# A change to a kernel

A Trainium2 kernel in raw Bass. Each change is traced through the code before it is run; then its result is given, and at the end why.

## The inputs

From the reference program:

~~~python
D_MODEL = 1024
BATCH = 1
SEQ = 512
DEPTH = 2
DEC_BATCH = 8
DEC_SEQ = 16
PAST_LEN = 512
CHUNK = 64
MIX_WIDTH = D_MODEL
RET_HEADS = 4
RET_HEAD_DIM = 64
RET_WIDTH = RET_HEADS * RET_HEAD_DIM
FOX_HEADS = 8
FOX_HEAD_DIM = 64
FOX_WIDTH = FOX_HEADS * FOX_HEAD_DIM
CONV_DIM = MIX_WIDTH - RET_WIDTH - FOX_WIDTH
CONV_W = 3
FFN_CONV_W = 3
D_FF = 256 * ((8 * D_MODEL // 3 + 255) // 256)
FOX_QBLOCK = 128
ROPE_BASE = 10000.0
NORM_EPS = 1e-6
PROJ_SIZES = (RET_WIDTH,) * 4 + (FOX_WIDTH,) * 3 + (FOX_HEADS,) + (CONV_DIM,) * 3
PROJ_DIM = sum(PROJ_SIZES)
kernel_name = "hybrid_streaming_retention_fox_conv"
_drawn_inputs = setup_inputs
def setup_inputs(seed: int = 0) -> dict:
    key = jax.random.key(seed)
    ks = jax.random.split(key, 24)
    f32 = jnp.float32
    nrm = lambda k, shape, sc: jax.random.normal(k, shape, f32) * sc
    return {
        "x_prompt": nrm(ks[0], (BATCH, SEQ, D_MODEL), 1.0),
        "x_sample": nrm(ks[1], (DEC_BATCH, DEC_SEQ, D_MODEL), 1.0),
        "cache_fox_k": nrm(ks[2], (DEPTH, DEC_BATCH, PAST_LEN, FOX_HEADS, FOX_HEAD_DIM), 1.0),
        "cache_fox_v": nrm(ks[3], (DEPTH, DEC_BATCH, PAST_LEN, FOX_HEADS, FOX_HEAD_DIM), 1.0),
        "cache_fox_logf": jax.nn.log_sigmoid(jax.random.uniform(ks[4], (DEPTH, DEC_BATCH, PAST_LEN, FOX_HEADS), f32, 1.0, 6.0)),
        "state_ret": nrm(ks[5], (DEPTH, DEC_BATCH, RET_HEADS, RET_HEAD_DIM, RET_HEAD_DIM), 0.3),
        "state_conv": nrm(ks[6], (DEPTH, DEC_BATCH, CONV_W - 1, CONV_DIM), 1.0),
        "state_ffn_conv": nrm(ks[7], (DEPTH, DEC_BATCH, FFN_CONV_W - 1, D_FF), 1.0),
        "norm_mix": 1.0 + nrm(ks[8], (DEPTH, D_MODEL), 0.02),
        "w_in": nrm(ks[9], (DEPTH, D_MODEL, PROJ_DIM), D_MODEL ** -0.5),
        "ret_gn_gain": 1.0 + nrm(ks[10], (DEPTH, RET_WIDTH), 0.02),
        "fox_q_gain": 1.0 + nrm(ks[11], (DEPTH, FOX_HEADS, FOX_HEAD_DIM), 0.02),
        "fox_k_gain": 1.0 + nrm(ks[12], (DEPTH, FOX_HEADS, FOX_HEAD_DIM), 0.02),
        "fox_f_bias": jax.random.uniform(ks[13], (DEPTH, FOX_HEADS), f32, 1.0, 6.0),
        "conv_w": nrm(ks[14], (DEPTH, CONV_W, CONV_DIM), CONV_W ** -0.5),
        "w_out": nrm(ks[15], (DEPTH, MIX_WIDTH, D_MODEL), MIX_WIDTH ** -0.5),
        "norm_ffn": 1.0 + nrm(ks[16], (DEPTH, D_MODEL), 0.02),
        "w_gate": nrm(ks[17], (DEPTH, D_MODEL, D_FF), D_MODEL ** -0.5),
        "w_up": nrm(ks[18], (DEPTH, D_MODEL, D_FF), D_MODEL ** -0.5),
        "ffn_conv_w": nrm(ks[19], (DEPTH, FFN_CONV_W, D_FF), FFN_CONV_W ** -0.5),
        "w_down": nrm(ks[20], (DEPTH, D_FF, D_MODEL), D_FF ** -0.5),
    }
def setup_inputs(seed=0):
    import zlib
    import numpy as np
    out = dict(_drawn_inputs(seed))
    spreads = {}
    factors = {'ret_gn_gain': 6.532, 'fox_q_gain': 8.0, 'fox_k_gain': 2.873}
    for name, (base, spread) in spreads.items():
        noise = np.random.default_rng([zlib.crc32(name.encode()), seed]).standard_normal(out[name].shape)
        drawn = base * np.exp(spread * noise) if base else spread * noise
        out[name] = __import__('jax').numpy.asarray(drawn.astype(out[name].dtype))
    for name, factor in factors.items():
        out[name] = (out[name] * factor).astype(out[name].dtype)
    return out
~~~

## The kernel

This version passes the check below. Parts that the changes do not touch are left out, as marked.

~~~python
from contextlib import ExitStack
import numpy as np
import concourse.bass as bass
from concourse import mybir
F32 = mybir.dt.float32
F32R = mybir.dt.float32r
BF16 = mybir.dt.bfloat16
ACT = mybir.ActivationFunctionType
ALU = mybir.AluOpType
X = mybir.AxisListType.X
P = 128
D = 1024
KT = D // P
SEQ, NB, NS, PAST = 512, 8, 16, 512
NTOK = SEQ + NB * NS
TT = NTOK // P
TP = SEQ // P
TS = TP
DEPTH = 2
RH, HD, FH = 4, 64, 8
RW, FW, CW = RH * HD, FH * HD, 256
# ... lines 22 to 37 left out
SLABS = G0 + 4 + 6 * (PAIRS - 1) + 2
LOOP0 = G0 + 4
DLAST = SLABS - 2
EV = 16
EV_LAST = LOOP0 + EV * (PAIRS - 1)
EVENTS = EV_LAST + 2
# ... lines 44 to 50 stand in the diff
NCONST = _at
def tables():
    p = np.arange(P)
    gamma = 1.0 - 2.0 ** (-5.0 - np.arange(RH))
    c = np.zeros((P, NCONST), np.float32)
    def put(name, a):
        o, n = CONST[name]
        c[:, o:o + n] = np.asarray(a).reshape(P, n)
    put("ident", np.eye(P))
    pos = np.stack([t * P + p for t in range(TP)] + [PAST + p % NS], 1)
    inv = np.float32(10000.0) ** (-np.arange(HD // 2, dtype=np.float32) / (HD // 2))
    ang = (pos.astype(np.float32)[:, :, None] * inv[None, None, :].astype(np.float32)).astype(np.float64)
    put("cs", np.stack([np.cos(ang), np.sin(ang)], 2))
    left = np.stack([SEQ - 1 - (t * P + p) for t in range(TP)] + [NS - 1 - p % NS], 1)
    put("kdec", gamma[None, None, :] ** left[:, :, None] * HD ** -0.5)
    par = p // HD
    put("qdec", np.stack([gamma[2 * hp + par][:, None] ** (p[None, :] % NS + 1) for hp in range(2)], 1))
    put("g16", np.stack([gamma[2 * hp + par] ** NS for hp in range(2)], 1))
    put("tri", (np.arange(896)[None, :] - 384) >= p[:, None])
# ... lines 70 to 90 left out
class Banks:
# ... lines 92 to 100 left out
    def loop(self, times, jobs):
        per = [0] * 8
        for _, bank in jobs:
            per[bank] += 1
        self.per = per
        for key, bank in jobs:
# ... lines 107 to 110 left out
    def count(self, key, l, it):
        bank, before, per = self.jobs[key]
        v = l * self.n[bank] + (before + 1)
        return v if per is None else v + it * per[bank]
    def bank(self, key):
        return self.jobs[key][0]
# ... lines 117 to 132 left out
TURN_BANKS = {"rt": (5, 5, 6, 6, 7), "qT": (7, 7, 2, 2, 1), "kT": (0, 5, 6, 0, 5)}
# ... lines 134 to 181 left out
def plan_banks(banks):
# ... lines 183 to 219 left out
    turns("kT")
    j("cs", 6)
    j("cc", 0)
# ... lines 223 to 256 left out
def build(nc, a):
    with ExitStack() as ctx:
# ... lines 259 to 262 left out
        bank = [ctx.enter_context(nc.psum_tensor(f"bank{i}", [P, 512], F32)) for i in range(8)]
        B = Banks([sem(f"full{i}") for i in range(8)], [sem(f"free{i}") for i in range(8)])
# ... lines 265 to 267 left out
        top = [base]
        def at(name, shape, dt, offset):
            n = size[dt]
            for s in shape[1:]:
                n *= s
            return nc.alloc_sbuf_tensor_at(name, shape, dt, offset=offset), offset + (n + 31) // 32 * 32
        def own(name, shape, dt=F32):
            t, top[0] = at(name, shape, dt, top[0])
            return t
        def region(*groups):
            start, ends, out = top[0], [], []
            for g in groups:
                o = start
                for name, shape, dt in g:
                    t, o = at(name, shape, dt, o)
                    out.append(t)
# ... lines 284 to 289 stand in the diff
            return const[:, o:o + n]
        maskb = own("maskb", [P, (2 + NB) * P], BF16)
        raw = own("raw", [P, SLOTS, 1024])
        whi = own("whi", [P, SLOTS, 1024], F32R)
        wlo = own("wlo", [P, SLOTS, 1024], F32R)
        x = own("x", [P, TT, D])
# ... lines 296 to 303 left out
        lfx = own("lfx", [P, TP, 104])
# ... lines 305 to 312 left out
        (fqg, fkg, gng, t2f, qbd) = region(
# ... lines 314 to 316 left out
        (gains, os_, ncc) = region(
            [("gains", [P, D], F32)],
            [("os", [P, 4, P], F32), ("ncc", [P, PAST], F32R)])
        (eb, wfl) = region([("eb", [P, 2, P], F32R)], [("wfl", [P, KT, 2, FH], F32R)])
        (fqT, fkT, fv, h11, h12, guhi, gulo, gact, t2h, t2l, s1, s2) = region(
            [("fqT", [P, 4, NTOK], F32), ("fkT", [P, 4, NTOK], F32), ("fv", [P, TT, FW], F32)],
            [("h11", [P, 4, HALF], F32), ("h12", [P, 4, HALF], F32)],
# ... lines 324 to 334 stand in the diff
            [("rows", [NTAP, CW + DFF], F32)],
            [("gpad", [P, 2, PADDED], F32), ("gu", [P, 2, NTOK], F32), ("gap", [P, 512], F32),
             ("lrows", [NLAST, CW + DFF], F32), ("t4l", [P, 4, HALF], F32R), ("s3", [P, 512], F32), ("s4", [P, 512], F32)],
            [("by_gpad", [P, 2, PADDED], F32), ("by_gu", [P, 2, NTOK], F32), ("by_gap", [P, 512], F32),
# ... lines 339 to 345 stand in the diff
            [("flr", [2 * FH, NTOK], F32)],
# ... lines 347 to 354 stand in the diff
            [("tA", [P, 2, 512], F32), ("n2", [P, 2, 512], F32), ("n1", [P, 512], F32)],
            [("ptr", [P, 2, 2, 512], F32), ("rso", [P, 2 * P], F32),
             ("qw", [P, 2, P], F32)],
            [("pf", [P, 3, 2, 512], F32)],
            [("k0", [P, 2, PAST], F32)],
            [("ps", [P, 2, 640], F32), ("pTs", [P, 2, 640], F32), ("ob", [P, 2, P], F32)])
        def key_home(n, p_):
            return kT[:, p_, :] if n > 0 else k0[:, p_, :] if p_ < 2 else kT[:, p_ - 2, :]
        oc = ccs
        kcache = (kb, kbo)
        sums = {"S1": s1, "S2": s2, "S3": s3, "S4": s4}
        t_full = {"T1": h11, "T2": t2f, "T3": h12, "T4": h21}
        t_hi_lo = {"B11": (hhi[:, 0:4, 0:HALF], hlo[:, 0:4, 0:HALF]), "B21": (hhi[:, 4:8, 0:HALF], hlo[:, 4:8, 0:HALF]),
                   "B22": (hhi[:, 4:8, HALF:], hlo[:, 4:8, HALF:]), "T1": (t1h, t1l), "T2": (t2h, t2l),
                   "T3": (t3h, t3l), "T4": (t4h, t4l)}
# ... lines 370 to 523 left out
        def apart(eng):
            eng.sem_inc(parted, 1)
# ... lines 526 to 530 left out
        def _(sp):
# ... lines 532 to 584 left out
            for l in range(DEPTH):
# ... lines 586 to 588 left out
                sp.dma_start(rows[0:16, 0:CW], one("state_conv").rearrange("o b w c -> (o b w) c")).then_inc(rows_in, 16)
                sp.dma_start(rows[0:16, CW:], one("state_ffn_conv").rearrange("o b w c -> (o b w) c")).then_inc(rows_in, 16)
                sp.dma_start(rows[16:19, 0:CW], one("conv_w").rearrange("o w c -> (o w) c")).then_inc(rows_in, 16)
                sp.dma_start(rows[16:19, CW:], one("ffn_conv_w").rearrange("o w c -> (o w) c")).then_inc(rows_in, 16)
# ... lines 593 to 597 left out
                sp.dma_start(decp[:, :, :], a["c_decay"][:, 0:RH * P]).then_inc(dec_in, 16)
                sp.dma_start(decq[:, :, :], a["c_decay"][:, 2 * RH * P:]).then_inc(dec_in, 16)
                sp.dma_start(decs[:, :, :], a["c_decay"][:, RH * P:2 * RH * P]).then_inc(dec_in, 16)
# ... lines 601 to 627 left out
                sp.dma_start(a["p_fox_logf"][bass.ds(l, 1)].rearrange("o b (t p) h -> p (o b t) h", p=P),
                             lf[:, 0:TP, :]).then_inc(stores, 16)
# ... lines 630 to 641 left out
                sp.dma_start(a["p_fox_v"][bass.ds(l, 1)].rearrange("o b (t p) h d -> p (o b t) (h d)", p=P),
                             fv[:, 0:TP, :]).then_inc(stores, 16)
# ... lines 644 to 671 left out
                def ffn_loads(it, further):
# ... lines 673 to 676 left out
                    if further:
                        wait_lo(sp, 15, l, it)
                        apart(sp)
# ... lines 680 to 686 left out
                apart(sp)
# ... lines 688 to 693 left out
                if l + 1 < DEPTH:
                    B.wait_full(sp, ("g", "loop", "a4"), l, PAIRS - 2)
                    apart(sp)
                    wait_lo(sp, 15, l, PAIRS - 2)
                    apart(sp)
                    first_loads(l + 1, l + 1)
                for g in range(2, 6):
                    B.wait_taken(sp, ("last", g), l)
                    apart(sp)
                sp.wait_ge(gu_ready, l * PAIRS + PAIRS)
                apart(sp)
                for k_, (p_, s_), c0, c1 in ((0, ("p_conv", "s_conv"), 0, CW), (1, ("p_ffn", "s_ffn"), CW, CW + DFF)):
                    sp.dma_start(a[p_][bass.ds(l, 1)].rearrange("o b w c -> (o b w) c"), lrows[0:2, c0:c1]).then_inc(stores, 16)
                    sp.dma_start(a[s_][bass.ds(l, 1)].rearrange("o b w c -> (o b w) c"), lrows[2:18, c0:c1]).then_inc(stores, 16)
                if l + 1 < DEPTH:
# ... lines 709 to 711 left out
                    apart(sp)
            for t in range(TT):
                sp.wait_ge(x_done, 2 * TT * DEPTH + TT + t + 1)
                dst = a["y_prompt"][0, t * P:(t + 1) * P, :] if t < TP else a["y_sample"].rearrange("b s d -> (b s) d")
# ... lines 716 to 721 left out
        def _(pool):
# ... lines 723 to 727 left out
            pool.memset(lfx[:, :, :], 0.0)
# ... lines 729 to 735 left out
            def norm(which, l):
                for t in range(TT):
                    pool.wait_ge(sumsq, l * (2 * TT) + which * TT + t + 1)
                    apart(pool)
                    rsqrt(SS + t, VAR + t, RS + t, 1, 1.0 / D, rstd)
            for l in range(DEPTH):
# ... lines 742 to 744 left out
                apart(pool)
                pool.tensor_scalar(fqg[:, :], fqg[:, :], HD ** -0.5, None, ALU.mult)
                for t in range(TT):
# ... lines 748 to 750 left out
                    pool.tensor_tensor(kw[:, t, :].rearrange("p (h d) -> p h d", h=RH),
                                       n2[:, t % 2, 256:512].rearrange("p (h d) -> p h d", h=RH),
                                       K("kdec").rearrange("p (t h) -> p t h", t=TT)[:, t, :].unsqueeze(2).to_broadcast([P, RH, HD]),
# ... lines 754 to 759 left out
                apart(pool)
                rsqrt(GV, GQ, GR, TT * RH, 1.0 / HD, gn_r)
                for t in range(TT):
                    pool.wait_ge(fss, l * (2 * TT) + t + 1)
                    apart(pool)
                    rsqrt(FSS[0] + 8 * t, FVAR[0] + 8 * t, FRS[0] + 8 * t, FH, 1.0 / HD, frs)
                pool.wait_ge(lc_in, l * 64 + 64)
# ... lines 767 to 772 stand in the diff
                    apart(pool)
                    rsqrt(FSS[1] + 8 * t, FVAR[1] + 8 * t, FRS[1] + 8 * t, FH, 1.0 / HD, frs)
                pool.wait_ge(nc_ready, l + 1)
                B.wait_taken(pool, "taps", l)
                apart(pool)
                pool.memset(upad[:, :, 0:2], 0.0)
                for ft in range(2):
                    pool.tensor_copy(upad[:, ft, 2 + SEQ:].rearrange("p (b s) -> p b s", b=NB)[:, :, 0:2],
# ... lines 781 to 783 left out
                apart(pool)
                for ft in range(2):
                    pool.tensor_copy(last[:, ft, 0:2], upad[:, ft, SEQ:SEQ + 2])
                    pool.tensor_copy(last[:, ft, 2:18].rearrange("p (b w) -> p b w", b=NB),
                                     upad[:, ft, 2 + SEQ:].rearrange("p (b s) -> p b s", b=NB)[:, :, NS:NS + 2])
                pool.drain().then_inc(u_last, 1)
                def queries(b, u):
# ... lines 791 to 795 left out
                    pool.tensor_tensor(eb[:, u, :], K("e0"), K("bsel")[:, b:b + 1].to_broadcast([P, P]), ALU.mult)
# ... lines 797 to 799 left out
                apart(pool)
# ... lines 801 to 803 left out
                apart(pool)
                for b in range(NB):
                    if b >= 2:
                        B.wait_full(pool, ("ss", b - 2), l)
                        apart(pool)
# ... lines 809 to 811 left out
                apart(pool)
                pool.memset(gpad[:, :, 0:2], 0.0)
                def ffn_pads(c):
                    for f in range(2):
                        tp = taps[:, bass.ds(c + f, 1), :] if not isinstance(c, int) else taps[:, c + f:c + f + 1, :]
                        pool.tensor_copy(gpad[:, f, 2 + SEQ:].rearrange("p (b s) -> p b s", b=NB)[:, :, 0:2],
# ... lines 818 to 820 left out
                def ffn_last(c):
                    for f in range(2):
                        lp = last[:, bass.ds(c + f, 1), :] if not isinstance(c, int) else last[:, c + f:c + f + 1, :]
                        pool.tensor_copy(lp[:, 0, 0:2], gpad[:, f, SEQ:SEQ + 2])
                        pool.tensor_copy(lp[:, 0, 2:18].rearrange("p (b w) -> p b w", b=NB),
                                         gpad[:, f, 2 + SEQ:].rearrange("p (b s) -> p b s", b=NB)[:, :, NS:NS + 2])
                    pool.drain().then_inc(glast, 1)
                def weight_sums(kind, it, before):
                    other = "u" if kind == "g" else "g"
                    for j in range(2):
                        wait_loaded_loop(pool, (0 if kind == "g" else 4) + j, l, it)
                        apart(pool)
                    for name, out, x_, y_, op in (("S1", s1, quarter(kind, "A21"), quarter(kind, "A22"), ALU.add),
                                                  ("S2", s2, by_k(s1[:, :]), quarter(kind, "A11"), ALU.subtract),
                                                  ("S3", s3, quarter(kind, "A11"), quarter(kind, "A21"), ALU.subtract),
                                                  ("S4", s4, quarter(kind, "A12"), by_k(s2[:, :]), ALU.subtract)):
                        if before is not None:
                            wait_lo(pool, wino_event(other, dict(WINO_SUMS)[name]), l, before)
                            apart(pool)
# ... lines 840 to 845 left out
                apart(pool)
                ffn_last(2)
                def ffn_side(it, further):
                    pool.wait_ge(gconv, it * 2 + (l * (2 * PAIRS) + 2))
                    apart(pool)
# ... lines 851 to 853 left out
                    apart(pool)
# ... lines 855 to 861 left out
        def _(act):
# ... lines 863 to 937 left out
            for l in range(DEPTH):
# ... lines 939 to 954 left out
                def silu_tile(t):
# ... lines 956 to 958 left out
                    act.activation(rv[:, t, :], bk[:, 0:256], ACT.Copy).then_inc(B.free[B.bank(("c", 1, t))], 1)
# ... lines 960 to 981 left out
                act.activation(gnsq[:, :, :], gnd[:, :, :], ACT.Square).then_inc(gn_sq, 1)
# ... lines 983 to 1000 left out
                B.wait_full(act, "cs", l)
                act.activation(ncp[0:104, :], bank[B.bank("cs")][0:104, :], ACT.Copy, scale=-1.0).then_inc(nct_ready, 1)
                B.wait_full(act, "cc", l)
                bk = bank[B.bank("cc")]
                act.activation(ncc[0:64, :], bk[0:64, :], ACT.Copy, scale=-1.0)
                act.activation(nct[64:128, :], bk[64:128, :], ACT.Copy, scale=-1.0).then_inc(nct_ready, 1)
# ... lines 1007 to 1135 left out
                def pair(it, further, first=False):
# ... lines 1137 to 1142 left out
                    act.activation(guhi[:, :, :], gu[:, :, :], ACT.Copy).then_inc(gu_hi, 1)
# ... lines 1144 to 1186 left out
                act.activation(guhi[:, 0, :], gu[:, 0, :], ACT.Copy).then_inc(gu_hi_end, 1)
                act.wait_ge(gu_done, l * PAIRS + PAIRS)
                act.activation(guhi[:, 1, :], gu[:, 1, :], ACT.Copy).then_inc(gu_hi_end, 1)
                for g in range(6):
                    B.wait_full(act, ("last", g), l)
                    act.activation(lrows[:, g * 512:(g + 1) * 512], bank[B.bank(("last", g))][0:NLAST, :],
                                   ACT.Copy).then_inc(B.free[B.bank(("last", g))], 1)
        @block.vector
        def _(dve):
            split_to = [0]
            def split(n, l):
                dve.wait_ge(hi_split, nth(n, l))
                if n in (FL, FL + 1):
                    dve.tensor_tensor(forget_part(n, 1), forget_raw(n), forget_part(n, 0).bitcast(F32),
                                      ALU.subtract).then_inc(lo_split, 1)
                    return
                s_, w_ = slot(n), width(n)
                dve.tensor_tensor(wlo[:, s_, 0:w_], raw[:, s_, 0:w_], whi[:, s_, 0:w_].bitcast(F32),
                                  ALU.subtract).then_inc(lo_split, 1)
# ... lines 1206 to 1209 left out
            def part_lo(kind, i, l, it):
# ... lines 1211 to 1214 left out
                dve.tensor_tensor(by_k(part(False, s_)), src, by_k(part(True, s_).bitcast(F32)),
                                  ALU.subtract).then_inc(lo_split, 1)
            def down_lo(c, l, it):
                dve.wait_ge(hi_split, event(7 + c, l, it))
                dve.tensor_tensor(wlo[:, c, :], raw[:, slot(LOOP0 + 2 + c), :], whi[:, c, :].bitcast(F32),
                                  ALU.subtract).then_inc(lo_split, 1)
            def lo(out, full_, hi):
                return dve.tensor_tensor(out, full_, hi.bitcast(F32), ALU.subtract)
            def norm(which, l, splits, before=lambda t: None):
                def remainder(t):
                    for g in range(2):
                        key = ("hT", which, t, g)
                        dve.wait_ge(h_hi, l * (4 * TT) + which * (2 * TT) + 2 * t + g + 1)
                        lo(hlo[:, 4 * g:4 * g + 4, t * P:(t + 1) * P],
                           bank[B.bank(key)][:, :].rearrange("p (k n) -> p k n", k=4),
                           hhi[:, 4 * g:4 * g + 4, t * P:(t + 1) * P]).then_inc(B.free[B.bank(key)], 1)
                for t in range(TT + 1):
                    if which == 0 or t != TP - 1:
# ... lines 1233 to 1244 left out
                    if which == 1 and t == TP - 1:
# ... lines 1246 to 1259 left out
            ident = K("ident")
            dve.tensor_tensor(small[:, 536:544], ident[:, 0:8], ident[:, 32:40], ALU.add)
            for r0 in (64, 96):
                dve.drain()
                dve.tensor_tensor(small[:, 536:544], small[:, 536:544], ident[:, r0:r0 + 8], ALU.add)
            dve.drain()
            dve.tensor_copy(sel[:, :, :], small[:, 536:544].unsqueeze(2).to_broadcast([P, FH, P])).then_inc(sel_ready, 1)
            for l in range(DEPTH):
                split_to[0] = 0
                def complete_last(t):
                    for t_ in (0, 1) if t == 0 else range(t + 1, min(t + 2, TT)):
                        add_last(t_, l - 1)
                if l == 0:
                    norm(0, l, {0: 0, 1: 2})
                else:
# ... lines 1275 to 1280 stand in the diff
                    dve.drain()
                    B.wait_full(dve, key, l)
                    bk = bank[B.bank(key)]
                    xh = bk[:, :].rearrange("p (h s d) -> p h s d", h=8, s=2)
                    ta = tA[:, 0, :]
                    tb = tA[:, 1, :].rearrange("p (h s d) -> p h s d", h=8, s=2)
                    cos = cs[:, t, 0, :].unsqueeze(1)
                    sin = cs[:, t, 1, :].unsqueeze(1)
# ... lines 1289 to 1299 left out
                    dve.tensor_tensor(nv[:, :, 0, :], tav[:, :, 0, :], tb[:, :, 0, :], ALU.subtract)
# ... lines 1301 to 1310 left out
                def masked_values(h):
# ... lines 1312 to 1315 left out
                    dve.tensor_tensor(vm[:, h % 2, :].rearrange("p (b e) -> p b e", b=NB),
                                      rv[:, TS, h * HD:(h + 1) * HD].unsqueeze(1).to_broadcast([P, NB, HD]),
                                      K("bmask")[:, 0:NB].unsqueeze(2).to_broadcast([P, NB, HD]),
                                      ALU.mult).then_inc(vm_ready, 1)
                B.wait_taken(dve, ("c", 1, TS), l)
                def products(hp):
                    for par in range(2):
                        key = ("rs", hp, par)
                        B.wait_full(dve, key, l)
                        dve.tensor_tensor(ptr[:, hp, par, :].rearrange("p (c n) -> p c n", c=TP),
                                          bank[B.bank(key)][:, :].rearrange("p (c n) -> p c n", c=TP),
                                          decp[:, 2 * hp + par, :].unsqueeze(1).to_broadcast([P, TP, P]),
                                          ALU.mult).then_inc(B.free[B.bank(key)], 1)
                products(0)
                dve.tensor_tensor(decq[:, :, :], rT[:, 0:2, P:SEQ], decq[:, :, :], ALU.mult)
                B.wait_full(dve, "rst", l)
                chunk_of = [bank[B.bank("rst")][:, c * 2 * HD:(c + 1) * 2 * HD] for c in range(TP)]
                dve.tensor_copy(st[:, 0, :], chunk_of[0])
                dve.drain()
                dve.tensor_tensor(st[:, 1, :], st[:, 0, :], chunk_of[1], ALU.add)
                dve.drain()
                dve.tensor_tensor(st[:, 2, :], st[:, 1, :], chunk_of[2], ALU.add)
                dve.drain()
                dve.tensor_tensor(pst[:, :, :].rearrange("p c n -> p (c n)"), st[:, 2, :], chunk_of[3],
# ... lines 1340 to 1344 left out
                dve.tensor_tensor(qw[:, :, :], rT[:, 0:2, SEQ:], K("qdec").rearrange("p (c n) -> p c n", c=2),
                                  ALU.mult).then_inc(qw_ready, 1)
                for par in range(2):
                    key = f"rss{par}"
                    B.wait_full(dve, key, l)
                    dve.tensor_tensor(ptr[:, 0, 0, :].rearrange("p (c r n) -> p c r n", c=2, r=2)[:, :, par, :],
                                      bank[B.bank(key)][:, 0:2 * P].rearrange("p (c n) -> p c n", c=2),
                                      decs[:, :, :].rearrange("p (c r) n -> p c r n", r=2)[:, :, par, :],
# ... lines 1353 to 1356 left out
                for hp in range(2):
                    key = f"rds{hp}"
                    dve.scalar_tensor_tensor(out=s0[:, hp, :], in0=s0[:, hp, :], scalar=K("g16")[:, hp:hp + 1],
# ... lines 1360 to 1362 left out
                def by_pair(ap, hp):
                    return ap.rearrange("p (t h r) -> p t h r", t=TP, h=2)[:, :, hp, :]
                for hp in range(2):
                    key = ("ro", hp)
                    B.wait_full(dve, key, l)
                    dve.tensor_reduce(by_pair(col(GS, 16), hp),
                                      bank[B.bank(key)][:, :].rearrange("p (t r d) -> p t r d", t=TP, r=2), X, ALU.add)
# ... lines 1370 to 1374 left out
                for hp in range(2):
                    key = ("ro", hp)
                    dve.tensor_tensor(gnd[:, 0:16, :].rearrange("p (t h r) d -> p t h r d", t=TP, h=2)[:, :, hp],
                                      bank[B.bank(key)][:, :].rearrange("p (t r d) -> p t r d", t=TP, r=2),
                                      by_pair(col(GM, 16), hp).unsqueeze(3).to_broadcast([P, TP, 2, HD]),
                                      ALU.subtract).then_inc(B.free[B.bank(key)], 1)
                dve.tensor_tensor(gnd[:, 16:20, :], bank[B.bank("rsoT")][:, 0:4 * HD].rearrange("p (g d) -> p g d", g=4),
                                  col(GM + 16, 4).unsqueeze(2).to_broadcast([P, 4, HD]),
                                  ALU.subtract).then_inc(B.free[B.bank("rsoT")], 1)
# ... lines 1384 to 1386 left out
                dve.tensor_reduce(col(GV, 20), gnsq[:, :, :], X, ALU.add).then_inc(gn_v, 1)
                upto(C0 + 12, l)
                dve.wait_ge(gn_r, l + 1)
                dve.tensor_tensor(gnsq[:, :, :], gnd[:, :, :], col(GR, 20).unsqueeze(2).to_broadcast([P, 20, HD]), ALU.mult)
                dve.drain()
                dve.wait_ge(gs_ready, l + 1)
                dve.tensor_tensor(gs[:, :, :].rearrange("p t c -> p (t c)"), gnsq[:, :, :].rearrange("p g d -> p (g d)"),
                                  gs[:, :, :].rearrange("p t c -> p (t c)"), ALU.mult).then_inc(oret, 1)
                for c in (2, 3):
# ... lines 1396 to 1399 left out
                    for t in range(TT + 1):
# ... lines 1401 to 1403 left out
                        if t > 0:
# ... lines 1405 to 1412 left out
                            if s_ >= 2:
                                B.wait_full(dve, ("qT" if c == 2 else "kT", s_ - 2), l)
# ... lines 1415 to 1426 left out
                    if c == 2:
                        _, az, e, u_, lnu, d_, r_, q_, w_, o_ = (n1[:, 40 * i:40 * i + 40] for i in range(10))
# ... lines 1429 to 1444 left out
                        dve.tensor_tensor(q_, lnu, q_, ALU.mult)
                        dve.drain()
                        dve.tensor_tensor(q_, q_, w_, ALU.add)
                        dve.drain()
                        dve.scalar_tensor_tensor(out=lf[:, :, :].rearrange("p t h -> p (t h)"), in0=z, scalar=0.0, in1=q_,
                                                 op0=ALU.min, op1=ALU.subtract)
# ... lines 1451 to 1456 stand in the diff
                                          K("bmask").unsqueeze(2).to_broadcast([P, 16, FH]), ALU.mult).then_inc(lexp_ready, 1)
                        upto(k_ + 6, l)
                upto(C0 + 19 + 3, l)
                dve.wait_ge(nct_ready, l * 3 + 1)
                for r0 in (32, 96):
                    ins = dve.scalar_tensor_tensor(out=ncp[r0:r0 + 8, :], in0=bank[B.bank("cs")][r0:r0 + 8, :], scalar=-1.0,
                                                   in1=ncp[r0:r0 + 8, :].bitcast(F32), op0=ALU.mult, op1=ALU.subtract)
                ins.then_inc(B.free[B.bank("cs")], 1)
                dve.wait_ge(nct_ready, l * 3 + 2)
                dve.tensor_copy(ctot[:, :], bank[B.bank("cc")][:, PAST - 1:PAST])
                dve.scalar_tensor_tensor(out=ncc[64:128, :], in0=bank[B.bank("cc")][64:128, :], scalar=-1.0,
                                         in1=nct[64:128, :].bitcast(F32), op0=ALU.mult,
                                         op1=ALU.subtract).then_inc(B.free[B.bank("cc")], 1)
# ... lines 1470 to 1475 left out
                lo(ncn[64:128, :], wcn[64:128, :], wcnh[64:128, :]).then_inc(nc_ready, 1)
# ... lines 1477 to 1479 left out
                def mul_bank(out_of, key, other):
                    ft, half = key[-2:]
                    for c0, c1, t0 in token_pieces(half):
                        src = bank[B.bank(key)][:, c0:c1]
                        t1 = None if t0 is None else t0 + c1 - c0
                        ins = dve.tensor_tensor(out_of(ft, t0, t1), by_batch(src) if t0 is None else src, other(ft, t0, t1),
                                                ALU.mult)
                    return ins
                def plain(buf):
                    return lambda ft, t0, t1: by_batch(buf[:, ft, SEQ:]) if t0 is None else buf[:, ft, t0:t1]
                def in_padded(buf):
                    return lambda ft, t0, t1: (by_batch(buf[:, ft, 2 + SEQ:])[:, :, 2:] if t0 is None
                                               else buf[:, ft, 2 + t0:2 + t1])
                def conv_out(buf):
                    return lambda ft, t0, t1: (by_batch(buf[:, ft, NY - NB * (NS + 2):NY])[:, :, 2:] if t0 is None
# ... lines 1495 to 1506 left out
                for i in range(4):
# ... lines 1508 to 1510 left out
                    mul_bank(in_padded(upad), key, plain(ccs)).then_inc(B.free[B.bank(key)], 1)
# ... lines 1512 to 1535 left out
                def conv_times(ft, half):
                    key = ("cb_", ft, half)
                    B.wait_full(dve, key, l)
                    mul_bank(plain(oc), key, conv_out(ycv)).then_inc(B.free[B.bank(key)], 1)
                def heads_lo(hp):
                    key = ("fo", hp)
                    dve.wait_ge(cat_hi, l * HIS + (2 + hp if hp < 3 else 8))
                    lo(hlo[:, 2 + hp, 0:SEQ], bank[B.bank(key)][:, :],
                       hhi[:, 2 + hp, 0:SEQ]).then_inc(B.free[B.bank(key)], 1)
                def tokens_lo(g):
# ... lines 1546 to 1548 left out
                    lo(hlo[:, 0:2, 256 * g:256 * g + w_], bank[B.bank(key)][:, :].rearrange("p (r c) -> p r c", r=2)[:, :, 0:w_],
# ... lines 1550 to 1561 left out
                for n in range(2, NU + 3):
# ... lines 1563 to 1568 left out
                    if n == 6:
                        dve.wait_ge(cat_hi, l * HIS + 1)
                        lo(hlo[:, 6:8, :], oc[:, :, :], hhi[:, 6:8, :]).then_inc(cat_lo, 1)
# ... lines 1572 to 1623 left out
                lo(hlo[:, 2:6, SEQ:], os_[:, :, :], hhi[:, 2:6, SEQ:]).then_inc(cat_lo, 1)
# ... lines 1625 to 1641 left out
                def t_low(i):
                    dve.wait_ge(t_hi, l * 4 + i)
                    hi, lo_ = t_hi_lo[f"T{i}"]
                    lo(lo_[:, :, :], t_full[f"T{i}"][:, :, :], hi[:, :, :]).then_inc(t_lo, 1)
# ... lines 1646 to 1659 left out
                dve.tensor_tensor(h11[:, :, :], h12[:, :, :], h11[:, :, :], ALU.subtract).then_inc(t_sum, 1)
                dve.drain()
                dve.tensor_tensor(t2f[:, :, :], h22[:, :, :], h11[:, :, :], ALU.subtract).then_inc(t_sum, 1)
                upto(G0 + 3, l)
                dve.tensor_tensor(h12[:, :, :], h22[:, :, :], h12[:, :, :], ALU.subtract).then_inc(t_sum, 1)
                dve.drain()
                dve.tensor_tensor(h21[:, :, :], h21[:, :, :], t2f[:, :, :], ALU.subtract).then_inc(t_sum, 1)
# ... lines 1667 to 1681 left out
                for i in range(4):
                    key = ("u", "pro", i // 2, i % 2)
                    B.wait_full(dve, key, l)
                    mul_bank(plain(gu), key, conv_out(gact)).then_inc(B.free[B.bank(key)], 1)
# ... lines 1686 to 1698 left out
                def first_sums(l):
# ... lines 1700 to 1706 left out
                    lo(gulo[:, :, :], gu[:, :, :], guhi[:, :, :]).then_inc(gu_ready, 1)
# ... lines 1708 to 1725 left out
                def turn_sums(it):
# ... lines 1727 to 1729 left out
                    lo(gulo[:, :, :], gu[:, :, :], guhi[:, :, :]).then_inc(gu_ready, 1)
# ... lines 1731 to 1809 left out
        def _(pe):
            ident = K("ident")
            identb = maskb[:, 0:P]
            def mm(out, lhsT, rhs, start, stop):
                return pe.matmul(out, lhsT=lhsT, rhs=rhs, start=start, stop=stop, skip_group_check=True)
# ... lines 1815 to 1896 left out
            for l in range(DEPTH):
# ... lines 1898 to 1963 left out
                def retained(hp):
# ... lines 1965 to 1968 left out
                    for c in range(TP):
                        ts = slice(c * P, (c + 1) * P)
                        for par in range(2):
                            h = 2 * hp + par
                            ins = mm(bank[B.bank(key)][64 * par:64 * par + 64, ts], rv[:, c, h * HD:(h + 1) * HD],
                                     ptr[:, hp, par, ts], True, c == 0)
                        for par in range(2) if c > 0 else ():
                            r0 = 64 * par
                            ins = mm(bank[B.bank(key)][r0:r0 + 64, ts], st[r0:r0 + 64, c - 1, hp * HD:(hp + 1) * HD],
                                     decq[r0:r0 + 64, hp, (c - 1) * P:c * P], False, True)
# ... lines 1979 to 1982 left out
                for t in range(TP):
                    for hp in range(2):
                        for par in range(2):
                            c = slice((2 * hp + par) * HD, (2 * hp + par + 1) * HD)
                            o = (2 * t + hp) * HD
                            ins = mm(bank[B.bank("rst")][64 * par:64 * par + 64, o:o + HD], kw[:, t, c], rv[:, t, c], True, True)
# ... lines 1989 to 1997 left out
                for hp in range(2):
# ... lines 1999 to 2002 left out
                    transposes(key, [(bank[B.bank(key)][:, t * P:(t + 1) * P], roT[:, hp, t * P:(t + 1) * P])
                                     for t in range(TP)], l)
                for par in range(2):
                    B.wait_room(pe, f"rss{par}", l)
                for hp in range(2):
                    for par in range(2):
                        r0 = 64 * par
                        key = f"rss{par}"
                        ins = mm(bank[B.bank(key)][:, hp * P:(hp + 1) * P], rT[r0:r0 + 64, 2 + hp, SEQ:],
                                 rT[r0:r0 + 64, hp, SEQ:], True, True)
                        if hp == 1:
                            fill(ins, key)
                for h in range(RH):
# ... lines 2016 to 2019 left out
                    if h % 2 == 0:
                        pe.wait_ge(vm_ready, l * RH + h + 2)
                        B.wait_room(pe, key, l)
                    ins = mm(bank[B.bank(key)][r0:r0 + 64, :], kw[:, TS, h * HD:(h + 1) * HD], vm[:, h % 2, :], True, True)
# ... lines 2024 to 2033 left out
                for hp in range(2):
                    for par in range(2):
                        h, r0 = 2 * hp + par, 64 * par
                        mm(out[r0:r0 + 64, hp * P:(hp + 1) * P], rv[:, TS, h * HD:(h + 1) * HD], ptr[:, 0, 0, h * P:(h + 1) * P],
                           hp == 0, False)
                for hp in range(2):
                    for b in range(NB):
                        c0 = hp * P + b * NS
                        for par in range(2):
                            r0 = 64 * par
                            ins = mm(out[r0:r0 + 64, c0:c0 + NS], s0[r0:r0 + 64, hp, b * HD:(b + 1) * HD],
# ... lines 2045 to 2049 left out
                                    for hp in range(2)], l)
                chunk2(0, [TS], l)
                for i in (1, 2):
                    chunk2(i, [3, TS], l)
                chunk2(3, range(TT), l)
                chunk(3, l, "qT", lambda t: pe.wait_ge(fn_ready, l * (2 * TT) + t + 1))
                chunk(4, l, "kT", lambda t: pe.wait_ge(fn_ready, l * (2 * TT) + TT + t + 1))
# ... lines 2057 to 2069 stand in the diff
                fill(mm(bank[B.bank("cn")][:, 0:P], lexp[:, :], K("tris"), True, True), "cn")
                def gated(ft, half):
                    fm_job(CB, [("cb_", ft, half)], l)
                def tokens_turned(g):
                    pe.wait_ge(oret, l + 1)
                    bk = bank[B.bank(("orT", g))]
# ... lines 2076 to 2087 left out
                B.wait_all_taken(pe, [(name, t) for name in ("qT", "kT") for t in range(TT)]
                                 + [("c", 4, t) for t in range(TT)], l)
                def scores(n):
# ... lines 2091 to 2095 left out
                    for p_ in range(4):
                        r = slice(32 * p_, 32 * p_ + 32)
                        mm(bn[r, 0:P], qbd[:, u, r], fkT[:, p_, SEQ:], True, False)
                    mm(bn[:, 0:P], eb[:, u, :], ncn[:, :], False, False)
                    fill(mm(bn[:, 0:P], identb, maskb[:, (2 + n) * P:(3 + n) * P], False, True), new)
# ... lines 2101 to 2103 left out
                    for p_ in range(4):
                        r = slice(32 * p_, 32 * p_ + 32)
                        mm(bp[r, :], qbd[:, u, r], key_home(n, p_), True, False)
                    fill(mm(bp[:, :], eb[:, u, :], ncc[:, :], False, True), past)
                units = fox_units()
                NU = len(units)
                for n in range(NU + 3):
                    if n < NU:
# ... lines 2112 to 2115 left out
                        for i, (qb, o, N) in enumerate(fox_offsets(qbs)):
                            for par in range(2):
                                r = slice(64 * par, 64 * par + 64)
                                mm(out[par][:, o:o + N], fqT[r, hp, qb * P:(qb + 1) * P], fkT[r, hp, 0:N], i == 0, False)
                        for qb, o, N in fox_offsets(qbs):
                            for par in range(2):
                                r = slice(64 * par, 64 * par + 64)
                                mm(out[par][:, o:o + N], sel[r, 2 * hp + par, :], ncp[r, 0:N], False, False)
                        for par in range(2):
                            for qb, o, N in fox_offsets(qbs):
                                ins = mm(out[par][:, o + N - P:o + N], identb, maskb[:, P:2 * P], False, True)
# ... lines 2127 to 2149 left out
                    if n >= 3:
# ... lines 2151 to 2157 left out
                        for qb, o, N in fox_offsets(qbs):
                            for k in range(qb + 1):
                                for par in range(2):
                                    h = 2 * hp + par
                                    ins = mm(bank[B.bank(key)][64 * par:64 * par + 64, qb * P:(qb + 1) * P],
# ... lines 2163 to 2306 left out
~~~

## The check

Each version is built for the chip and then run in the instruction-level simulator with its race detector on. The run must end, and the outputs must be finite and agree with the reference within bounds. A version can fail by a data race, a semaphore race, a deadlock, NaN or inf, wrong values, a read of memory that it has not written, or a refusal by the build. The simulator fills memory that was never written with NaN and refuses most reads of bytes that still belong to an earlier tile.

## Change 1, to the kernel above

~~~diff
--- before.py
+++ after.py
@@ -44,7 +44,7 @@
 assert SLABS % SLOTS == 0 and 6 % SLOTS == 0
 CONST = {}
 _at = 0
-for _name, _n in (("ident", P), ("cs", TT * 64), ("kdec", TT * RH), ("qdec", 2 * P), ("g16", 2), ("tri", 896),
+for _name, _n in (("ident", P), ("tri", 896), ("cs", TT * 64), ("kdec", TT * RH), ("qdec", 2 * P), ("g16", 2),
                   ("tris", P), ("bmask", 16), ("e0", P), ("bsel", NB), ("fsum", FH)):
     CONST[_name] = (_at, _n)
     _at += _n
@@ -284,6 +284,7 @@
                 ends.append(o)
             top[0] = max(ends)
             return out
+        tri, _ = at("tri", [P, CONST["tri"][1]], F32R, top[0] + 4 * CONST["tri"][0])
         const = own("const", [P, NCONST])
         def K(name):
             o, n = CONST[name]
@@ -324,11 +325,12 @@
             [("guhi", [P, 2, NTOK], F32R), ("gulo", [P, 2, NTOK], F32R), ("gact", [P, 2, NY], F32),
              ("t2h", [P, 4, HALF], F32R), ("t2l", [P, 4, HALF], F32R), ("s1", [P, 512], F32), ("s2", [P, 512], F32)])
         (gs, t4h) = region([("gs", [P, TT, RW], F32)], [("t4h", [P, 4, HALF], F32R)])
-        (rT, kw, rv, decp, decq, st, _, decs, s0, kb, kT, vb, _, pTf, _, ycv, rows, gpad, gu, _, lrows, t4l, s3, s4, _, _, _, h21, h22,
+        (rT, kw, rv, decp, decq, st, _, decs, s0, _, lfxh, lfxl, kb, kT, vb, _, pTf, _, ycv, rows, gpad, gu, _, lrows, t4l, s3, s4, _, _, _, h21, h22,
          _, _, _, xlo, xhi) = region(
             [("rT", [P, 4, NTOK], F32), ("kw", [P, TT, RW], F32), ("rv", [P, TT, RW], F32),
              ("decp", [P, RH, P], F32), ("decq", [P, 2, SEQ - P], F32), ("st", [P, TP - 1, 2 * HD], F32),
              ("by_st", [P, 384], F32), ("decs", [P, RH, P], F32), ("s0", [P, 2, NB * HD], F32)],
+            [("to_lfxh", [P, 6400], F32), ("lfxh", [P, TP, 104], F32R), ("lfxl", [P, TP, 104], F32R)],
             [("kb", [P, 4, FW], F32), ("kT", [P, 4, PAST], F32), ("vb", [P, 2, 4, FW], F32)],
             [("below", [P, 4, FW], F32), ("pTf", [P, 2, 2, 512], F32)],
             [("below_vb", [P, 3, 4, FW], F32), ("ycv", [P, 2, NY], F32)],
@@ -339,7 +341,7 @@
              ("h21", [P, 4, HALF], F32), ("h22", [P, 4, HALF], F32)],
             [("by_gpad2", [P, 2, PADDED], F32), ("by_gu2", [P, 2, NTOK], F32), ("by_gap2", [P, 512], F32),
              ("xlo", [P, 3, 512], F32R), ("xhi", [P, 3, 512], F32R)])
-        (upad, ccs, t3h, t3l, kbo, flr, vm, gnd, gnsq, _, roT, lc, lcd, lexp, nct) = region(
+        (upad, ccs, t3h, t3l, kbo, flr, vm, gnd, gnsq, _, roT, lc, lcd, lexp, nct, lcdl) = region(
             [("upad", [P, 2, PADDED], F32), ("ccs", [P, 2, NTOK], F32)],
             [("t3h", [P, 4, HALF], F32R), ("t3l", [P, 4, HALF], F32R)],
             [("kbo", [P, 4, FW], F32)],
@@ -347,8 +349,8 @@
             [("vm", [P, 2, 512], F32)],
             [("gnd", [P, TT * RH, HD], F32), ("gnsq", [P, TT * RH, HD], F32)],
             [("to_gnsq", [P, TT * RH * HD], F32), ("roT", [P, 2, SEQ], F32)],
-            [("lc", [P, 4, 64], F32), ("lcd", [P, 4, 2, 64], F32), ("lexp", [P, P], F32),
-             ("nct", [P, 512], F32R)])
+            [("lc", [P, 4, 64], F32), ("lcd", [P, 4, 2, 64], F32R), ("lexp", [P, P], F32),
+             ("nct", [P, 512], F32R), ("lcdl", [P, 4, 2, 64], F32R)])
         (xn, t1h, t1l, tA, n2, n1, ptr, rso, qw, pf, k0, ps, pTs, ob) = region(
             [("xn", [P, 2, D], F32)],
             [("t1h", [P, 4, HALF], F32R), ("t1l", [P, 4, HALF], F32R)],
@@ -767,6 +769,9 @@
                 apart(pool)
                 pool.tensor_copy(lcd[:, :, 0, :], lc[:, :, :])
                 pool.tensor_copy(lcd[:, :, 1, :], lc[:, :, :])
+                apart(pool)
+                pool.tensor_tensor(lcdl[:, :, 0, :], lc[:, :, :], lcd[:, :, 0, :].bitcast(F32), ALU.subtract)
+                pool.tensor_tensor(lcdl[:, :, 1, :], lc[:, :, :], lcd[:, :, 1, :].bitcast(F32), ALU.subtract)
                 pool.drain().then_inc(lcd_ready, 1)
                 for t in range(TT):
                     pool.wait_ge(fss, l * (2 * TT) + TT + t + 1)
@@ -1275,6 +1280,8 @@
                     norm(0, l, {0: 0, 2: 1, 3: 2}, complete_last)
                 upto(C0 + 5, l)
                 dve.wait_ge(consts_in, 16)
+                if l == 0:
+                    dve.tensor_copy(tri[:, :], K("tri"))
                 cs = K("cs").rearrange("p (t s d) -> p t s d", t=TT, s=2)
                 for t in range(TT):
                     key = ("c", 0, t)
@@ -1451,6 +1458,10 @@
                         dve.drain()
                         for r0 in (0, 32, 64, 96):
                             dve.tensor_copy(lfx[:, :, r0:r0 + 8], lf[:, 0:TP, :])
+                        dve.drain()
+                        dve.tensor_copy(lfxh[:, :, :], lfx[:, :, :])
+                        dve.drain()
+                        lo(lfxl[:, :, :], lfx[:, :, :], lfxh[:, :, :])
                         dve.drain().then_inc(lf_ready, 1)
                         dve.tensor_tensor(lexp[:, :].rearrange("p (b h) -> p b h", h=FH),
                                           lf[:, TS, :].unsqueeze(1).to_broadcast([P, 16, FH]),
@@ -2057,13 +2068,16 @@
                 pe.wait_ge(lf_ready, l + 1)
                 B.wait_room(pe, "cs", l)
                 for i in range(TP):
-                    ins = mm(bank[B.bank("cs")][0:104, P * i:], lfx[:, i, :], K("tri")[:, 384:896 - P * i], i == 0, i == TP - 1)
+                    for lf_ in (lfxh, lfxl):
+                        ins = mm(bank[B.bank("cs")][0:104, P * i:], lf_[:, i, :], tri[:, 384:896 - P * i],
+                                 i == 0 and lf_ is lfxh, i == TP - 1 and lf_ is lfxl)
                 fill(ins, "cs")
                 pe.wait_ge(lcd_ready, l + 1)
                 B.wait_room(pe, "cc", l)
                 for i in range(TP):
-                    ins = mm(bank[B.bank("cc")][:, P * i:], lcd[:, i, :, :].rearrange("p a b -> p (a b)"),
-                             K("tri")[:, 384:896 - P * i], i == 0, i == TP - 1)
+                    for lc_ in (lcd, lcdl):
+                        ins = mm(bank[B.bank("cc")][:, P * i:], lc_[:, i, :, :].rearrange("p a b -> p (a b)"),
+                                 tri[:, 384:896 - P * i], i == 0 and lc_ is lcd, i == TP - 1 and lc_ is lcdl)
                 fill(ins, "cc")
                 pe.wait_ge(lexp_ready, l + 1)
                 B.wait_room(pe, "cn", l)
~~~

### Trace

1. Hunks in order.
 - `CONST` order: `tri` moves to columns 128..1024. The tables from `cs` to `g16` shift.
 - `tri`: an F32R view laid over the `tri` part of `const`.
 - First region: `lfxh` and `lfxl` after a 6400-float spacer.
 - Second region: `lcd` becomes F32R and `lcdl` is appended after `nct`.
 - Pool: `apart(pool)`, then two subtractions into `lcdl` before `lcd_ready`.
 - DVE, `l == 0`: `tensor_copy(tri, K("tri"))`.
 - DVE: `lfxh` and `lfxl` are made before `lf_ready`.
 - PE: the `cs` and `cc` sums become 8 F32R matmuls each instead of 4 FP32 ones.

2. Constant layout. `tables()` writes through `CONST[name]` and `K` reads through it, so a reorder is consistent on both sides. `tri` starts at `top[0] + 4 * 128`, 512 bytes in, and takes 896 * 4 bytes. `const` follows at `top[0]`, so the view covers exactly columns 128..1024. `at` does not advance `top`. The load of `const` is left out.

3. In-place rounding. Does `dve.tensor_copy(tri[:, :], K("tri"))` harm itself? Source and destination are the same addresses, element for element, so even a two-port copy writes only the elements it has read. The values are 0 and 1, exact in a reduced format. `dve.wait_ge(consts_in, 16)` stands before it. The printed readers are PE's `cs` and `cc`, both behind `pe.wait_ge(lf_ready, l + 1)`, which DVE raises after a drain later in the same queue. At l=1 nothing rewrites it. No other reader of `tri` is printed.

4. Unpacking. The first region's group 1 has nine names, then `_, lfxh, lfxl`, then `kb`: this matches the new group's position. In the second, `lcdl` is last in both lists. Region one gains a group ending at 6400+416+416 = 7232 floats, below group 1's 8704. Group 1 in floats: `rT` 0..2560, `kw` ..3840, `rv` ..5120, `decp` ..5632, `decq` ..6400, `st` ..6784, spacer ..7168, `decs` ..7680, `s0` ..8704. In region two `lcdl` is at 1408..1920, below `ccs`'s end of 2600. Neither region grows.

5. `lfxh` 6400..6816 lies on `st`; `lfxl` 6816..7232 lies on 64 floats of `decs`. `decs` is last read by DVE in the `rss` products, earlier in DVE's own program, with drains and waits after. `st` is read by PE in `retained`. DVE's statistics wait full on `("ro", hp)`, whose transposes consume `roT`, made from the retained banks. DVE therefore writes `lfxh` after those reads.

6. Who overwrites `lfxh` before PE has read it? `vb` is 4096..8192, so `vb[:, 1]` at 6144..8192 covers it, and its load's wait is left out. `ycv` also starts at 6144 and is the convolution of `upad`. `upad` pads are set after `pool.wait_ge(nc_ready, l + 1)`, and `nc_ready` follows DVE's use of `cs`, hence PE's last read of `lfxl`. `ycv` must be read by `conv_times` before `vb[:, 1]` may land, so the load the passing kernel needs already lies behind these matmuls. `t4l` (6184..7464) belongs to the FFN.

7. `lcdl` 1408..1920 against `gnsq` and `roT` (both start at 1280) and `ccs` (1320..2600). Can Pool write while DVE still reads `gnsq`? Pool waits `lc_in`. The `lc` DMA lands on `gnd`, whose last reader is the product with `GR`; the first DVE increment after that product is `oret`, carried by the operation that reads `gnsq`. A load safe for `gnd` is thus safe for `gnsq`. `roT` was consumed before `ro`.

8. The later side of `lcdl`. ACT writes `nct` after `B.wait_full(act, "cc", l)`, so PE has finished with `lcdl`. `kbo` (0..2048) and `ccs` both overlap `nct` too and must follow its reading. The writer of `ccs` is not printed. Its first tokens overlap `nct`, which places that write after `cc` is full.

9. New DVE chain. `lfx` gets four copies, `drain`, `lfxh`, `drain`, `lo`, then `dve.drain().then_inc(lf_ready, 1)`. Each RAW has a drain. Columns 8..32 and the like come from `pool.memset(lfx[:, :, :], 0.0)`; DVE's copies already overlap that memset's bytes, so the same ordering covers the wider read. All 104 columns are written, so no NaN reaches PE.

10. Pool chain. `tensor_copy(lcd...)` twice, `apart(pool)`, then subtractions reading `lcd`. Does anything complete the copies? `apart` is `eng.sem_inc(parted, 1)`, a sequencer instruction, not a completion. The Trainium skill's GPSIMD reference says each Q7 core starts its share of the next instruction after finishing its share of the current one, and the stale hazard concerns partitions of a different core. Here every core reads its own 16 partitions: partition p of `lcd` is written and read by core p//16. On the chip this is ordered; whether the race detector grants it is not shown, and the left-out body of `rsqrt` would tell. The final `pool.drain().then_inc(lcd_ready, 1)` covers both outputs for PE.

11. PE `cs`. Trips i=0: N=512 into columns 0..512, start only with `lfxh`; then `lfxl` accumulates; i=1: N=384 from column 128; i=2: 256; i=3: 128, stop with `lfxl`. Slices `tri[:, 384:896 - P * i]` have matching widths. The first matmul covers the whole bank on 104 partitions, four quadrants, so every later one adds. `cc` is the same with M = 128. Both operands are F32R, and each output fits a bank. `fill(ins, ...)` hangs on the last matmul, so bank counts stay one per key.

12. Values. `tri` is exact; high plus low restores each log-forget value to nearly FP32, and the products are by 1 or 0 with FP32 accumulation. The halves duplicated in `lcd` (64+64 columns) are duplicated in `lcdl` likewise, so the rows 64..128 used by `ncc` stay consistent.

13. Weighing. No deadlock, uninitialised read, shape fault or precision loss appears. The riskiest new access is Pool's read of `lcd` right after writing it, closed only by per-core ordering; a data race there is the main alternative. The `vb` and `st` overlays are closed by `ycv` behind `nc_ready` and by `B.wait_full(dve, key, l)` for `ro`. The forecast is a pass.

Verdict before the run: it passes the check (chance of passing: 69 in 100).

### Result

The version failed with a data race.

~~~text
RaceCondition: Single-core race (core 0)
READ(lcd_146) without proper synchronization with prior op WRITE(lcd_146) which is Pool instruction #43, but this READ is only synchronized with Pool instructions through #41.
Prior Instruction I-906 :  PL TensorCopy out=[dt.float32r@lcd_146_set:[[512, 128], [128, 4], [1, 64]]] in=[dt.float32@lc_145_set:[[256, 128], [1, 256]]] 
Current Instruction I-909 :  PL TensorTensor out=[dt.float32r@lcdl_149_set:[[512, 128], [128, 4], [1, 64]]] in=[dt.float32@lc_145_set:[[256, 128], [1, 256]], dt.float32@lcd_146_set:[[512, 128], [128, 4], [1, 64]]] op=AluOpType.subtract 
~~~

## Trying a fix

Pool I-909, the first subtraction into `lcdl`, reads `lcd` half 0. Its writer is Pool I-906, `pool.tensor_copy(lcd[:, :, 0, :], lc[:, :, :])`, which the message counts as Pool #43, while the read is synchronized only through #41. The order in the code is copy, copy, `apart(pool)`, subtraction. `apart` is a bare `eng.sem_inc(parted, 1)`: it does not wait for either copy to complete. Step 10 saw this but let per-core order stand in for completion. The added subtractions set the fault off, since before them only the draining increment followed the copies. A repair must complete each copy before the subtraction that reads its half. One `pool.drain()` after the second copy does so for both halves. The printed DVE chain for `lfxh` and `lfxl` already has its drains.

~~~diff
--- before.py
+++ after.py
@@ -770,4 +770,5 @@
                 pool.tensor_copy(lcd[:, :, 0, :], lc[:, :, :])
                 pool.tensor_copy(lcd[:, :, 1, :], lc[:, :, :])
+                pool.drain()
                 apart(pool)
                 pool.tensor_tensor(lcdl[:, :, 0, :], lc[:, :, :], lcd[:, :, 0, :].bitcast(F32), ALU.subtract)
~~~

The drain completes both `lcd` copies before either subtraction, and the final drain still covers `lcdl` for PE. No semaphore count, address or value changes, and a drain behind two ready copies cannot deadlock. What remains is what the first fault may have hidden: the overlays of `lcdl` on `gnsq` and `roT`, and of `lfxh` and `lfxl` on `st`, `decs` and `vb`, some of whose waits are left out. These appear ordered, so a pass is likelier. Chance of passing: 77 in 100.

The patched version passed the check.

The run passed, which confirms that the drain closes the read of `lcd` and that the check finds no fault in the overlays; the patched version was not run on a chip. The patch cures the fault and keeps the whole change. The `apart(pool)` left behind the drain adds no completion.

## Why change 1 failed

The deciding rule comes from the message: Pool program order alone does not order this read after the write. The Trainium skill's PSUM page adds that before a sequencer-only instruction the sequencer waits only for dispatch, whereas a drain waits until the engine is idle. Before the change Pool never read `lcd` back at the printed lines; the drain that raises `lcd_ready` covered PE's read.

Chip harm is unclear. All operands start at partition 0, so each Q7 core reads partitions it wrote itself. The GPSIMD page warns of stale reads across different cores, and counts a write as complete only when its data has landed in SBUF. The simulator run does not settle what a chip would do with one core's write followed by its own read.

The trace in hindsight. Step 10 went wrong. It correctly called `apart` "a sequencer instruction, not a completion", then closed the race with "On the chip this is ordered". A warning about different cores was turned into a guarantee for the same core. Step 10 left open whether the race detector grants that order. Step 13 repeated that per-core ordering closes the read, which the message refutes for the check, and forecast a pass with the race as the main alternative.

The printed code showed the difference. In the Pool code `apart(pool)` often follows a wait, as after `pool.wait_ge(fss, l * (2 * TT) + t + 1)`, where it completes nothing. The change's own DVE chain puts `dve.drain()` between writing `lfxh` and reading it, and step 9 credited exactly those drains. The Pool chain has the same dependency without one. Step 10 looked to the left-out body of `rsqrt` for an answer that this comparison already suggested.

The patched version keeps the overlays of steps 5 to 8, so the check found no fault in them.

To carry over. When a change makes a Pool instruction read what a Pool instruction shortly before it wrote, look for a drain or a completion wait between them. A bare `sem_inc` does not count, and matching partitions per core do not satisfy the race detector.
